# A change to a kernel

A Trainium2 kernel in raw Bass. Each change is traced through the code before it is run; then its result is given, and at the end why.

## The inputs

From the reference program:

~~~python
D_MODEL = 1024
BATCH = 1
SEQ = 512
DEPTH = 2
N_MIXERS = 2
PLE_DIM = 256
ATT_HEADS = 16
ATT_HEAD_DIM = 64
ATT_WIDTH = ATT_HEADS * ATT_HEAD_DIM
QUERY_BLOCK = 128
REC_HEADS = 8
REC_KEY_DIM = 128
REC_VAL_DIM = 128
REC_WIDTH = REC_HEADS * REC_KEY_DIM
REC_VWIDTH = REC_HEADS * REC_VAL_DIM
CHUNK = 64
N_ATT_LAYERS = (DEPTH + 1) // 2
N_REC_LAYERS = DEPTH // 2
EPS = 1e-6
DEPTH_2 = 1
HEAD_DIM = 64
N_HEADS_A = 8
N_HEADS_B = 8
WIDTH_A = N_HEADS_A * HEAD_DIM
WIDTH_B = N_HEADS_B * HEAD_DIM
ROPE_DIM = HEAD_DIM // 4
ROPE_THETA = 500000.0
IDX_HEADS = 8
IDX_DIM = 64
TOPK_MAX = 256
BLOCK_Q = 128
D_FF = 4 * D_MODEL
IN_SPLITS = (WIDTH_A, WIDTH_A, WIDTH_A,
             WIDTH_B, WIDTH_B, WIDTH_B,
             IDX_HEADS * IDX_DIM, IDX_DIM,
             IDX_HEADS,
             D_MODEL, D_MODEL)
IN_COLS = sum(IN_SPLITS)
_drawn_inputs = setup_inputs
def setup_inputs(seed=0):
    out = dict(first_inputs(seed))
    for name, value in second_inputs(seed + 1).items():
        if name != "x":
            out[name + "_2"] = value
    return out
def setup_inputs(seed=0):
    import zlib
    import numpy as np
    out = dict(_drawn_inputs(seed))
    spreads = {}
    factors = {'b_ada_2': 4.807, 'g_post_mix_2': 3.677, 'g_pre_ffn_2': 3.712, 'g_post_ffn_2': 3.82}
    for name, (base, spread) in spreads.items():
        noise = np.random.default_rng([zlib.crc32(name.encode()), seed]).standard_normal(out[name].shape)
        drawn = base * np.exp(spread * noise) if base else spread * noise
        out[name] = __import__('jax').numpy.asarray(drawn.astype(out[name].dtype))
    for name, factor in factors.items():
        out[name] = (out[name] * factor).astype(out[name].dtype)
    return out
~~~

## The kernel

This version passes the check below. Parts that the changes do not touch are left out, as marked.

~~~python
from contextlib import ExitStack
import numpy as np
import concourse.bass as bass
from concourse import mybir
P = 128
T = 512
TT = T // P
D = 1024
KT = D // P
G = 512
HD = 64
NEG = -3.0e38
EPS = 1e-6
TOPK = min(256, T // 4)
# ... lines 15 to 22 left out
F32 = mybir.dt.float32
F32R = mybir.dt.float32r
I32 = mybir.dt.int32
# ... lines 26 to 32 left out
def out_stages(l, extra):
    return [(f"outa{l}", "DDDD", 2, 0, 0), (f"pt{l}", "DD", 0, 0, 0), *extra, (f"outb{l}", "DDDD", 2, 0, 0),
            (f"mid{l}", MID, 2, 0, 0), (f"pg{l}", "A" * 8, 4, 8, 0)]
STAGES = [
    ("tv0", TV, 2, 0, 0), ("v0", "AAAA", 2, 0, 0), ("fl0", "A", 0, 0, 0), ("q0", "A" * 8, 4, 0, 0), ("ka0", "AAAA", 2, 0, 0),
    ("ada_a", "A", 0, 0, 0), ("kb0", "AAAA", 2, 0, 0), ("ada_b", "A", 0, 0, 0), ("g0", "", 4, 0, 0),
    *out_stages(0, [("modt", "A", 0, 0, 0)]),
    ("tv1", TV, 2, 0, 0), ("v1", "AAAA", 2, 0, 0), ("fq1", "A" * 16, 8, 8, 0), ("g1", "", 4, 0, 0), ("at1", "A" * 8, 0, 8, 8),
    *out_stages(1, []),
    ("tv2", TV, 2, 0, 0), ("qi2", "AAAAAAADDDAA", 2, 4, 0), ("vb2", "AAAAAAA" * 4, 2, 0, 0), ("qka2", "A" * 16, 4, 8, 0),
    ("b2", "A" * 8, 4, 0, 0), ("ga2", "", 4, 0, 0), ("gb2", "", 4, 0, 0), ("merge2", "A" * 16, 4, 16, 8),
# ... lines 44 to 52 left out
SLOTS = 3
def stk(i, e, u):
    return 6 * i + 2 * (2 - u) + e + 1
class Chain:
    def __init__(self, eng, sem):
        self.eng, self.sem, self.n = eng, sem, 0
    def mark(self, ins):
        self.n += 1
        ins.then_inc(self.sem, 1)
    def wait(self):
        self.eng.wait_ge(self.sem, self.n)
    def after(self, ins):
        self.mark(ins)
        self.wait()
def build(nc, a):
    ctx = ExitStack()
    with ctx:
        def sb(name, shape, dt=F32):
            return ctx.enter_context(nc.sbuf_tensor(name, shape, dt))
        def sem(name):
            return ctx.enter_context(nc.semaphore(name))
        h = sb("h", [P, TT, D])
        slot, at = {}, {}
        for x in "ABCD":
            at[x] = nc.sbuf_base
            slot[x] = sb(f"slot_{x}", [P, 4096])
        feat = {x: slot[x][:, :].rearrange("p (k t) -> p k t", k=KT) for x in "ABCD"}
        tok = {x: slot[x][:, :].rearrange("p (t d) -> p t d", t=TT) for x in "ABCD"}
        xh, xl = sb("xh", [P, KT, T], F32R), sb("xl", [P, KT, T], F32R)
        y_at = nc.sbuf_base
        yh = sb("yh", [P, KT, T], F32R)
        yl_at = nc.sbuf_base
        yl = sb("yl", [P, KT, T], F32R)
        wk = nc.alloc_sbuf_tensor_at("work_hi", [P, KT, T], F32, offset=y_at)
        wl = nc.alloc_sbuf_tensor_at("work_lo", [P, KT, T], F32, offset=yl_at)
        raw, wh, wlo = [], [], []
        for s in range(SLOTS):
            raw_at = nc.sbuf_base
            raw.append(sb(f"w_raw{s}", [P, 4, G]))
            wlo.append(nc.alloc_sbuf_tensor_at(f"w_lo{s}", [P, 4, G], F32R, offset=raw_at))
            wh.append(sb(f"w_hi{s}", [P, 4, G], F32R))
        beside_h = [x[:, :, :].rearrange("p a (b c) -> p (a b) c", b=2) for x in wh]
        beside_l = [x[:, :, :].rearrange("p a (b c) -> p (a b) c", b=2) for x in wlo]
        beside_r = [x[:, :, :].rearrange("p a (b c) -> p (a b) c", b=2) for x in raw]
        ev = sb("ev", [P, 4, T])
        grow = sb("gain_row", [P, D])
        mask = sb("causal_mask", [P, T])
        ident = sb("ident", [P, P])
        small = sb("small_columns", [P, P])
# ... lines 102 to 106 left out
        lbc = sb("lb_cols", [P, 6, KT])
        stat = sb("stat", [P, 64])
        stat2 = sb("stat2", [P, 32])
        sel_neg = sb("head_select_neg", [P, 16], F32R)
        m8 = sb("max8", [P, 8])
        one = sb("one", [P, 1])
        perm = slot["D"][:, 3072:3200]
        rope = [slot["D"][:, 2048:2560], slot["D"][:, 2560:3072]]
        dup, perm_dup = slot["D"][:, 3200:3328], slot["D"][:, 3328:3456]
        wki = slot["B"][:, 2 * D:3 * D].rearrange("p (k n) -> p k n", k=KT)
        wki_h = nc.alloc_sbuf_tensor_at("w_ki_hi", [P, KT, P], F32R, offset=at["B"] + 12288)
        wki_l = nc.alloc_sbuf_tensor_at("w_ki_lo", [P, KT, P], F32R, offset=at["B"] + 8192)
        ki_raw = feat["A"][:, 7, :]
        idx_r = [feat["B"][:, j, :] for j in range(4)]
        ada_w = [wk[:, 0:4, :], wk[:, 4:8, :], wl[:, 0:4, :]]
        ada_acc = [wl[:, j, :] for j in range(4, 8)] + [ev[:, j, :] for j in range(4)] + [feat["D"][:, j, :] for j in range(4)]
        msum = ev[:, 0, 0:48]
        tok_p = slot["C"][:, 0:1024].rearrange("p (t d) -> p t d", t=TT)
        junk = [slot["C"][:, 2048 + D * j:3072 + D * j] for j in range(2)]
        mod_rows = slot["C"][0:48, 1024:1152]
        p_h = nc.alloc_sbuf_tensor_at("p_hi", [P, 2, T], F32R, offset=at["D"])
        p_l = nc.alloc_sbuf_tensor_at("p_lo", [P, 2, T], F32R, offset=at["D"] + 4096)
        g_row, s_row = slot["B"][:, 0:D], slot["B"][:, D:2 * D]
        g_row3, s_row3 = slot["A"][:, 0:D], slot["A"][:, D:2 * D]
        wfl = slot["B"][:, 3 * D:4 * D].rearrange("p (k n) -> p k n", k=KT)
        wfl_h = nc.alloc_sbuf_tensor_at("w_fl_hi", [P, KT, P], F32R, offset=at["B"] + 4096)
        wfl_l = nc.alloc_sbuf_tensor_at("w_fl_lo", [P, KT, P], F32R, offset=at["B"] + 8192)
        tri, ones, strict, strict_neg = (grow[:, j * P:j * P + P] for j in range(4))
        stk_sp = [[feat["A"][:, 3 * e + u, :] for u in range(3)] for e in range(2)]
# ... lines 136 to 142 stand in the diff
        r_f2 = wk[:, 0:4, :].rearrange("p a (b c) -> p (a b) c", b=2)
        r_tree = wl[:, 0:4, :].rearrange("p a (b c) -> p (a b) c", b=2)
# ... lines 145 to 150 stand in the diff
        top_s = [[ev[:, e, :], ev[:, 2 + e, :], wl[:, 4 + e, :]] for e in range(2)]
        top_p = [[wk[:, 4 + 2 * j + e, :] for j in range(2)] for e in range(2)]
        nmax, esum, rsum = stat[:, 16:24], stat[:, 48:56], stat[:, 56:64]
        ps = ctx.enter_context(nc.psum_tensor("banks", [P, 8, 512], F32))
        w_landed = [sem(f"w_landed{s}") for s in range(SLOTS)]
        w_split, w_ready, w_free = sem("w_split"), sem("w_ready"), sem("w_free")
        bank_full, free = sem("bank_full"), {"A": sem("free_act"), "D": sem("free_dve")}
        ev_free, hi_done = sem("ev_free"), sem("hi_done")
        const_in, late_in = sem("const_in"), sem("late_in")
        dve_self, act_self = sem("dve_self"), sem("act_self")
        stored = sem("stored")
        S = {}
        def sg(name):
            if name not in S:
                S[name] = sem(name)
            return S[name]
        def emptied(n):
            return free[WHO[n]], WHO[:n + 1].count(WHO[n])
        def cols(w, c0, n=G, k0=0, kn=4):
            return w[k0 * P:(k0 + kn) * P, c0:c0 + n].rearrange("(k p) n -> p k n", p=P)
# ... lines 171 to 180 left out
        def _(sp):
# ... lines 182 to 191 left out
            def load_groups(w, n, c0=0):
                for g in range(n):
                    load(cols(w, c0 + g * G))
                    load(cols(w, c0 + g * G, k0=4))
            def load_beside(w, c0):
                for t in range(4):
                    s = slot_of()
                    sp.dma_start(beside_r[s], cols(w, c0 + t * 256, 256, kn=KT)).then_inc(w_landed[s], 16)
# ... lines 200 to 219 left out
            for c0 in (2 * D, 2 * D + G, D, D + G, 0, G):
                load_groups(win1, 1, c0)
# ... lines 222 to 245 left out
        def _(pool):
            for c in range(CHUNKS):
                s, kn = c % SLOTS, rows_of_chunk(c)
                pool.wait_ge(w_split, c + 1)
                for k in range(kn):
                    ins = pool.tensor_tensor(wlo[s][:, k, :], raw[s][:, k, :], wh[s][:, k, :].bitcast(F32), ALU.subtract)
                ins.then_inc(w_ready, 1)
        @block.tensor
        def _(pe):
# ... lines 255 to 259 left out
            def three(out, s, k, act_h, act_l, ak, m, feature_major, start, stop):
                cut = slice(m * P, m * P + P)
                if feature_major:
                    w_h, w_l, x_h, x_l = wh[s][:, k, cut], wlo[s][:, k, cut], act_h[:, ak, :], act_l[:, ak, :]
# ... lines 264 to 266 left out
                w_h, w_l, x_h, x_l = wh[s][:, k, :], wlo[s][:, k, :], act_h[:, ak, cut], act_l[:, ak, cut]
# ... lines 268 to 270 left out
            def group(n, c, feature_major, act_h=xh, act_l=xl, a0=0, chunks=2, kn=4, ready=None, tile_ready=None):
                for ch in range(chunks):
                    pe.wait_ge(w_ready, c + (ch + 1))
                    for m in range(4):
# ... lines 275 to 287 left out
                        elif m == 3:
                            mm.then_inc(w_free, 1)
            def group_by_halves(n, c, act_h, act_l, tile_ready=None):
                for half in range(2):
                    for ch in range(2):
                        if half == 0:
                            pe.wait_ge(w_ready, c + (ch + 1))
                        for m in (2 * half, 2 * half + 1):
# ... lines 296 to 304 left out
                        if half == 1:
                            pe.drain().then_inc(w_free, 1)
            def groups(name, count, kinds, skip=0, **kw):
                n0, c0 = BASE[name][0] + 4 * skip, BASE[name][1] + 2 * skip
                for g in range(count):
                    group(n0 + 4 * g, c0 + 2 * g, kinds, **kw)
# ... lines 311 to 350 left out
            def beside(x, tile, k):
                c = BASE[x][1] + tile // 2
                cut = slice(tile % 2 * P, tile % 2 * P + P)
                if k == 0:
                    pe.wait_ge(sg(x + "_free"), tile + 1)
                    pe.wait_ge(w_ready, c + 1)
                w_h, w_l = beside_h[c % SLOTS][:, k, cut], beside_l[c % SLOTS][:, k, cut]
                pe.matmul(ps[:, 7, :], w_h, xh[:, k, :], start=k == 0, stop=False)
                pe.matmul(ps[:, 7, :], w_h, xl[:, k, :], start=False, stop=False)
                mm = pe.matmul(ps[:, 7, :], w_l, xh[:, k, :], start=False, stop=k == 7)
                if k == 7:
                    mm.then_inc(sg(x + "_full"), 1)
                    if tile % 2:
                        pe.drain().then_inc(w_free, 1)
# ... lines 365 to 367 left out
            def attention(x, pairs, bias, side, probs, turned, q_of, k_of, v_of):
                steps, per = 4 * pairs, pairs // 2
                for t in range(steps + 3):
                    if t < steps:
# ... lines 372 to 376 left out
                        for e in range(2):
                            hs = slice(HD * e, HD * e + HD)
# ... lines 379 to 381 left out
                        if bias:
                            for e in range(2):
                                hs = slice(HD * e, HD * e + HD)
                                pe.matmul(banks[e], sel_neg[hs, 2 * i + e:2 * i + e + 1].broadcast_to([HD, P]), bias_k[hs, 0:kw],
# ... lines 386 to 406 left out
                    if t < steps:
                        for k in SPREAD[per][t % per]:
                            beside(side, t // per, k)
# ... lines 410 to 438 left out
            attention("fox", 8, True, "g0", fox_s, fox_p, lambda i: feat["A"][:, i, :], lambda i: feat["B"][:, i, :],
                      lambda j, hd: tok["C"][:, j, HD * hd:HD * hd + HD])
            def out_and_ple(l):
# ... lines 442 to 454 left out
                groups(f"outb{l}", 1, False, act_h=yh, act_l=yl)
                n0, c0, _, _ = BASE[f"mid{l}"]
                pe.wait_ge(*emptied(BASE[f"pt{l}"][0] + 1))
                for half in range(2):
                    group(n0 + 8 * half, c0 + half, False, act_h=p_h, act_l=p_l, chunks=1, kn=2)
                    for t in (2 * half, 2 * half + 1):
                        turn(n0 + MID_T[t], t, h, (sg(f"post{l}"), t + 1))
                groups(f"pg{l}", 1, False, tile_ready=lambda m: emptied(n0 + MID_T[m] + 1))
                group_by_halves(BASE[f"pg{l}"][0] + 4, BASE[f"pg{l}"][1] + 2, xh, xl)
            out_and_ple(0)
            norm_and_values("tv1", sg("tv1_xn"))
            groups("v1", 1, False)
            groups("fq1", 4, True)
# ... lines 468 to 485 stand in the diff
                            beside("g1", 2 * i + unit // 8, unit % 8)
                if i > 0:
                    pe.wait_ge(sg("rec_out"), 2 * i)
                for e in range(2):
                    pe.wait_ge(sg("kd_ready"), 2 * i + (e + 1))
                    for j in range(TT - 1):
                        mm = pe.transpose(ps[:, 3 + e, j * P:j * P + P], k_[e][:, j * P:j * P + P], ident[:, :])
                    mm.then_inc(sg("kd_turned"), 1)
                for e in range(2):
                    v0 = (2 * i + e) * P
                    pe.wait_ge(sg("kd_copied"), 2 * i + (e + 1))
                    for j in range(TT - 1):
                        cut = slice(j * P, j * P + P)
                        mm = pe.matmul(ps[:, 5 + e, cut], r_kt[e][:, cut], tok["D"][:, j, v0:v0 + P], start=True, stop=True)
# ... lines 500 to 506 stand in the diff
                        if j > 0:
                            pe.wait_ge(sg("state"), 6 * i + (3 * e + j))
                            mm = pe.matmul(ps[:, 3 + e, cut], q_[e][:, cut], r_st[e][j - 1], start=False, stop=True)
                    mm.then_inc(sg("rec_full"), 1)
            pe.wait_ge(sg("g1_free"), 9)
            transposes("at1", tok["D"], (sg("o_normed"), 1))
            out_and_ple(1)
            norm_and_values("tv2", sg("tv2_xn"))
            def permuted(n, m, matrix, src):
                pe.wait_ge(*emptied(m))
                wait_bank(n)
                pe.matmul(bank(n), matrix, src, start=True, stop=True).then_inc(bank_full, 1)
            def rope_group(n, c):
                group(n, c, True)
                for m in range(4):
                    permuted(n + 4 + m, n + m, perm, ev[:, m, :])
# ... lines 523 to 532 left out
            permuted(n + 5, n, perm, ev[:, 0, :])
            permuted(n + 6, n + 1, perm, ev[:, 1, :])
# ... lines 535 to 540 left out
            permuted(n + 10, n + 2, perm, ev[:, 2, :])
            permuted(n + 11, n + 3, perm, ev[:, 3, :])
            n, c, _, _ = BASE["vb2"]
            for m in range(TT):
# ... lines 545 to 557 left out
                for q in range(1, TT):
# ... lines 559 to 561 left out
                    for e in range(2):
                        hs = slice(HD * e, HD * e + HD)
                        pe.matmul(bank(n + 2 * q + e - 1)[:, 0:kw], feat["A"][hs, m, q * P:q * P + P], ki_raw[hs, 0:kw],
                                  start=True, stop=True).then_inc(bank_full, 1)
                n += 7
            n0, c0, u0, _ = BASE["qka2"]
            for g in range(2):
                rope_group(n0 + 8 * g, c0 + 2 * g)
            n0, c0, _, _ = BASE["b2"]
            for g in range(2):
                group(n0 + 4 * g, c0 + 2 * g, True)
# ... lines 573 to 579 left out
            for i in range(4):
                qs, ks = feat["D"][:, i, :], feat["D"][:, 4 + i, :]
                for unit in range(4):
                    beside("gb2", 2 * i, unit)
                for j in reversed(range(TT)):
                    for e in range(2):
                        hs, u = slice(HD * e, HD * e + HD), STK_UNIT[j][0]
                        if i > 0:
                            pe.wait_ge(sg("stk_att"), stk(i - 1, e, u))
                        mm = pe.matmul(unit_bank(e, j, j), ks[hs, j * P:j * P + P], qs[hs, j * P:T], start=True, stop=True)
                        if j < 3:
                            mm.then_inc(sg("stk_z"), 1)
                for unit in range(4, 11):
                    beside("gb2", 2 * i + unit // 8, unit % 8)
                for j in reversed(range(TT)):
                    for e in range(2):
                        hs = slice(HD * e, HD * e + HD)
                        pe.wait_ge(sg("stk_sp"), stk(i, e, STK_UNIT[j][0]))
                        pe.matmul(unit_bank(e, j, j), ks[hs, j * P:j * P + P], qs[hs, j * P:T], start=True, stop=False)
# ... lines 599 to 605 left out
                for unit in range(11, 16):
                    beside("gb2", 2 * i + 1, unit % 8)
                if i > 0:
                    pe.wait_ge(sg("stk_out"), i)
                for j in range(TT):
                    for e in range(2):
                        hs, v0 = slice(HD * e, HD * e + HD), G + i * P + HD * e
                        u, o = STK_UNIT[j]
                        pe.wait_ge(sg("stk_att"), stk(i, e, u))
                        mm = pe.matmul(ps[hs, 6, j * P:T], tok["C"][:, j, v0:v0 + HD], stk_at[e][u][:, o:o + (TT - j) * P],
# ... lines 616 to 619 left out
            n0, c0, _, _ = BASE["merge2"]
            for g in range(4):
                group(n0 + 4 * g, c0 + g, True, act_h=yh, act_l=yl, a0=4 * (g % 2), chunks=1)
# ... lines 623 to 627 left out
            def half_of(half, m, ch):
                cut, s, w = slice(2 * half * P, 2 * half * P + 2 * P), (c + ch) % SLOTS, slice(m * P, m * P + P)
                out = bank(n0 + 8 + m)[:, cut]
                for k in range(4):
                    pe.matmul(out, wh[s][:, k, w], xh[:, 4 * ch + k, cut], start=ch == 0 and k == 0, stop=False)
                    pe.matmul(out, wh[s][:, k, w], xl[:, 4 * ch + k, cut], start=False, stop=False)
                    mm = pe.matmul(out, wlo[s][:, k, w], xh[:, 4 * ch + k, cut], start=False, stop=ch == 1 and k == 3)
# ... lines 635 to 659 left out
        def _(act):
            A = Chain(act, act_self)
            highs = [0]
            def high(c):
# ... lines 664 to 668 left out
                act.activation(wh[s][:, 0:kn, :], raw[s][:, 0:kn, :], ACT.Copy).then_inc(w_split, 1)
            def high_after(name, d=0):
                high(BASE[name][1] + d + 2)
            def empty(n, dst, func=ACT.Copy, **kw):
                act.wait_ge(bank_full, n + 1)
                act.activation(dst, ps[:, n % 8, :], func, **kw).then_inc(free["A"], 1)
            def empty_to_ev(n, u, func=ACT.Copy, **kw):
                act.wait_ge(ev_free, u + 1)
                empty(n, ev[:, u % 4, :], func, **kw)
            squares = []
            def square(name, src, total, to=None):
# ... lines 680 to 682 left out
                to = (junk[j % 2] if to is None else to)[:, 0:src.shape[1]]
# ... lines 684 to 694 left out
            def turned(name, n, t):
                for b in range(2):
                    act.wait_ge(bank_full, n + b + 1)
                    act.activation(xh[:, 4 * b:4 * b + 4, t * P:t * P + P], ps[:, (n + b) % 8, :].rearrange("p (k c) -> p k c", k=4),
                                   ACT.Copy).then_inc(sg(name + "_hi"), 1)
# ... lines 700 to 725 left out
            def out_and_ple(l):
# ... lines 727 to 739 left out
                for k in range(2):
                    act.wait_ge(bank_full, n + k + 1)
                    act.activation(p_h[:, k, :], ps[:, (n + k) % 8, :], ACT.Copy).then_inc(sg(f"pt{l}_hi"), 1)
                if l == 0:
                    n = BASE["modt"][0]
                    act.wait_ge(bank_full, n + 1)
                    act.activation(mod_rows, ps[0:48, n % 8, 0:P], ACT.Copy).then_inc(free["A"], 1)
# ... lines 747 to 756 left out
                for half in range(2):
                    for m in range(TT):
                        empty(n0 + 8 * half + m, token_dst("A", half)(m))
                    high_after(f"mid{l}", half)
                    for t in (2 * half, 2 * half + 1):
# ... lines 762 to 774 left out
                def square_of_half(m):
                    half, t = divmod(m, 4)
                    act.wait_ge(sg(f"pg{l}_h"), m + 1)
                    c = (28 if half else 8) + t
                    square(name, h[:, t, half * G:half * G + G], stat[:, c:c + 1])
# ... lines 780 to 799 left out
            def beside(x, tile, dst):
                act.wait_ge(sg(x + "_full"), tile + 1)
                act.activation(dst, ps[:, 7, :], ACT.Copy).then_inc(sg(x + "_free"), 1)
            def attention(x, pairs, side, probs, turned, emptied):
                steps, per = 4 * pairs, pairs // 2
                for t in range(steps + 2):
# ... lines 806 to 815 left out
                    if t >= 2:
                        b = t - 2
                        kw = (b % 4 + 1) * P
                        for e in range(2):
# ... lines 820 to 822 left out
                            act.activation(turned[e][b % 2][:, 0:kw], ps[:, 4 + e, 0:kw], ACT.Copy).then_inc(sg(x + "_evac"), 1)
            def gate_of_fox(tile):
                g, th = feat["A"][:, tile, :], feat["B"][:, tile, :]
                act.wait_ge(sg("g0_full"), tile + 1)
                act.activation(g, ps[:, 7, :], ACT.Copy, scale=0.5).then_inc(sg("g0_free"), 1)
                act.wait_ge(sg("g0_free"), tile + 2)
                act.activation(th, g, ACT.Tanh).then_inc(sg("g0_tanh"), 1)
            act.dma_start(ident[:, :], a["c_ident"]).then_inc(const_in, 16)
# ... lines 831 to 833 left out
            act.dma_start(mask[:, :], a["c_mask"]).then_inc(late_in, 16)
            act.dma_start(grow[:, :], a["norm_post"][0].partition_broadcast(P)).then_inc(sg("grow0"), 16)
            act.wait_ge(const_in, 48)
            A.after(act.activation(stat[:, 40:48], c_col, ACT.Silu))
            act.sem_inc(sg("c_silu"), 1)
            act.preload_act_table_set("sqrt_and_others")
            for t in range(TT):
                act.wait_ge(sg(f"x_in{t}"), 16)
                square("tv0", h[:, t, :], stat[:, 8 + t:9 + t], to=tok["A"][:, t, :])
# ... lines 843 to 854 left out
            A.after(act.activation(feat["B"][:, 7, :], feat["B"][:, 6, :], ACT.Abs))
            A.after(act.activation(feat["B"][:, 7, :], feat["B"][:, 7, :], ACT.Exp, scale=-1.0))
            act.activation(feat["B"][:, 7, :], feat["B"][:, 7, :], ACT.Ln, bias=1.0).then_inc(sg("fl_ln"), 1)
            empty_groups("q0", 2, lambda m: feat["A"][:, m, :], scale=HD ** -0.5)
            act.wait_ge(sg("fox_bias"), 1)
            empty_groups("ka0", 1, lambda m: feat["B"][:, m, :])
            for name, c0, c1 in (("ada_a", 0, 32), ("ada_b", 32, 48)):
                n = BASE[name][0]
                act.wait_ge(bank_full, n + 1)
                act.activation(msum[:, c0:c1], ps[:, n % 8, c0:c1], ACT.Copy).then_inc(free["A"], 1)
                if c0 == 0:
                    empty_groups("kb0", 1, lambda m: feat["B"][:, 4 + m, :])
            act.sem_inc(sg("g0_free"), 1)
            attention("fox", 8, "g0", fox_s, fox_p, gate_of_fox)
            act.wait_ge(sg("lb_sub"), 1)
            act.activation(lbc[:, 3:5, :], lbc[:, 3:5, :], ACT.Exp).then_inc(sg("lb_exp"), 1)
            out_and_ple(0)
            empty_groups("v1", 1, lambda m: tok["D"][:, m, G:D])
            n0, _, u0, _ = BASE["fq1"]
            for m in range(8):
                if m % 4 == 0:
                    high_after("fq1", m // 2)
                empty_to_ev(n0 + m, u0 + m, ACT.Sigmoid)
                if m % 4 == 3:
                    high_after("fq1", m // 2)
# ... lines 880 to 889 stand in the diff
                    act.activation(r_kt[e], ps[:, 3 + e, 0:384], ACT.Copy).then_inc(sg("kd_copied"), 1)
                for e in range(2):
                    act.wait_ge(sg("rec_full"), 2 * i + (e + 3))
                    for j in range(TT):
                        act.activation(r_junk[:, (4 * e + j) % 2 * P:(4 * e + j) % 2 * P + P], ps[:, 3 + e, j * P:j * P + P],
                                       ACT.Square, accum_out=stat2[:, i * 8 + 4 * e + j:i * 8 + 4 * e + j + 1])\
                           .then_inc(sg("junk"), 1)
                        act.wait_ge(sg("junk"), 8 * i + (4 * e + j + 1))
                    act.activation(tok["D"][:, :, (2 * i + e) * P:(2 * i + e + 1) * P],
                                   ps[:, 3 + e, :].rearrange("p (t d) -> p t d", t=TT), ACT.Copy).then_inc(sg("rec_out"), 1)
            gated("at1", gate1, scale=ocol[:, 0:1])
            out_and_ple(1)
            act.dma_start(rope[0], a["c_cos"]).then_inc(sg("rope_in"), 16)
            act.dma_start(rope[1], a["c_sin"]).then_inc(sg("rope_in"), 16)
            act.dma_start(slot["D"][:, 3072:3456], a["c_perm"]).then_inc(sg("rope_in"), 16)
# ... lines 905 to 918 left out
            for m, b in enumerate((5, 6, 10, 11)):
                empty(n + b, feat["A"][:, m, :])
            n = BASE["vb2"][0]
            for m in range(TT):
# ... lines 923 to 925 left out
                for j in range(6):
# ... lines 927 to 931 left out
                    act.activation(idx_r[b % 4][:, 0:kw], ps[:, (n + 7 * m + j + 1) % 8, 0:kw], ACT.Relu).then_inc(free["A"], 1)
# ... lines 933 to 940 left out
            act.sem_inc(sg("ga2_free"), 1)
            attention("top", 4, "ga2", top_s, top_p, lambda tile: beside(
                "ga2", tile, feat["A"][:, tile, :] if tile < 2 else feat["B"][:, GATE_A[tile], :]))
            for k in range(KT):
                src = feat["A"][:, GATE_A.index(k), :] if GATE_A.index(k) < 2 else feat["B"][:, k, :]
# ... lines 946 to 993 left out
            for half in range(2):
                for m in (2 * half, 2 * half + 1):
                    square_of_bank("outb2", BASE["outb2"][0] + m, stat[:, 4 + m:5 + m])
                    root("outb2", stat[:, 12 + m:13 + m], stat[:, 4 + m:5 + m], stat[:, m:m + 1])
                if half == 0:
# ... lines 999 to 1026 left out
            for m in range(8):
                half, t = divmod(m, 4)
                act.wait_ge(*emptied(n + m))
                square("post3", tok["B"][:, t, half * G:half * G + G], stat[:, 4 * half + t:4 * half + t + 1])
# ... lines 1031 to 1037 left out
        def _(dve):
            V = Chain(dve, dve_self)
            dve.sem_inc(ev_free, 4)
# ... lines 1041 to 1052 left out
            def inverse_roots(dst, x, minus_half, y2):
                V.mark(dve.tensor_scalar(minus_half, x, -0.5, None, ALU.mult))
                V.after(dve.tensor_scalar(dst.bitcast(I32), x.bitcast(I32), -0.5, float(0x5F3759DF), ALU.mult, ALU.add))
# ... lines 1056 to 1059 left out
            def unit_rows(name, t, g, s=None):
# ... lines 1061 to 1064 left out
                dve.sem_inc(sg(name + "_xn"), 1)
# ... lines 1066 to 1075 left out
            def gain_of_second_half(l, m):
                n = BASE[f"outb{l}"][0] + m
                dve.wait_ge(sg(f"outb{l}_squared"), m + 1)
                V.mark(dve.tensor_tensor(tok["B"][:, m, G:D], ps[:, n % 8, :], grow[:, G:D], ALU.mult))
                dve.wait_ge(sg(f"outb{l}_root"), m + 1)
                V.wait()
# ... lines 1082 to 1089 left out
            def gated(name, gate):
                n0, _, u0, s0 = BASE[name]
                for m in range(8):
                    dve.wait_ge(sg(name + "_silu"), m + 1)
                    dve.wait_ge(*emptied(n0 + m))
                    e = ev[:, (u0 + m) % 4, :]
                    V.after(dve.tensor_tensor(e, e, gate(m), ALU.mult))
                    split_tile(e, s0 + m, Y, m).then_inc(ev_free, 1)
            def out_and_ple(l):
# ... lines 1099 to 1110 left out
                def add_gated(m):
                    half, t = divmod(m, 4)
                    dve.wait_ge(*emptied(n0 + m))
                    e = ev[:, (u0 + m) % 4, :]
                    hh = h[:, t, half * G:half * G + G]
                    V.after(dve.tensor_tensor(e, e, tok["A"][:, t, half * G:half * G + G], ALU.mult))
                    V.after(dve.tensor_tensor(hh, hh, e, ALU.add))
                    dve.sem_inc(ev_free, 1)
                    dve.sem_inc(sg(f"pg{l}_h"), 1)
# ... lines 1120 to 1126 left out
                if l:
# ... lines 1128 to 1130 left out
                    dve.sem_inc(sg("ki_split"), 1)
# ... lines 1132 to 1173 left out
            def gated_output_of_fox(i):
                g, w = feat["A"][:, i, :], feat["B"][:, i, :]
# ... lines 1176 to 1179 left out
                dve.sem_inc(sg("fox_out"), 1)
# ... lines 1181 to 1186 left out
            def modulation():
                dve.wait_ge(sg("c_silu"), 1)
                for n in range(12):
                    acc = ada_acc[n]
                    for c in (2 * n, 2 * n + 1):
# ... lines 1192 to 1199 left out
                        dve.sem_inc(sg("ada_used"), 1)
                    dve.sem_inc(sg("ada_acc"), 1)
# ... lines 1202 to 1210 left out
                dve.sem_inc(sg("mod_ready"), 1)
            def forget_bias():
# ... lines 1213 to 1222 left out
                dve.sem_inc(sg("fox_bias"), 1)
# ... lines 1224 to 1237 left out
            dve.sem_inc(sg("fl_split"), 1)
# ... lines 1239 to 1254 left out
            V.after(dve.tensor_scalar(lbc[:, 5, :], lbc[:, 0, :], -1.0, None, ALU.mult))
            n0, _, u0, _ = BASE["fq1"]
            for m in range(8):
                dve.wait_ge(*emptied(n0 + m))
                e = ev[:, (u0 + m) % 4, :]
                V.mark(dve.tensor_scalar(feat["B"][:, m, :], e, lbc[:, 0, m:m + 1], lbc[:, 1, m:m + 1], ALU.mult, ALU.add))
                V.after(dve.tensor_scalar(feat["C"][:, m, :], e, lbc[:, 5, m:m + 1], lbc[:, 0, m:m + 1], ALU.mult, ALU.add))
                dve.sem_inc(ev_free, 1)
                below = feat["B"][:, m, :]
                for w in (2, 4, 8, 16, 32, 64, 128):
                    pairs_ = below.rearrange("p (n c) -> p n c", c=2)
                    out = r_f2[:, m, :] if w == 2 else r_tree[:, m, TREE[w]:TREE[w] + T // w]
                    V.after(dve.tensor_tensor(out.unsqueeze(2), pairs_[:, :, 0:1], pairs_[:, :, 1:2], ALU.mult))
# ... lines 1268 to 1276 stand in the diff
                    dve.wait_ge(sg("lev_used"), 16 * i + (2 * s + e - 1))
                    if s == 1:
                        V.after(dve.tensor_tensor(q_[e], q_[e], feat["B"][:, 2 * i + e, :], ALU.mult))
                        dve.sem_inc(sg("lev_qk"), 1)
                        return
# ... lines 1282 to 1305 stand in the diff
                        u = ps[:, 5 + e, j * P:j * P + P]
                        if j == 0:
                            V.after(dve.tensor_copy(r_st[e][0], u))
                        else:
                            V.after(dve.scalar_tensor_tensor(out=r_st[e][j], in0=r_st[e][j - 1],
                                                             scalar=r_tree[:, 2 * i + e, TREE[128] + j:TREE[128] + j + 1],
                                                             in1=u, op0=ALU.mult, op1=ALU.add))
                        dve.sem_inc(sg("state"), 1)
            dve.wait_ge(sg("rec_out"), 8)
            root = wk[:, 0, 0:32]
            V.after(dve.tensor_scalar(stat2[:, 0:32], stat2[:, 0:32], 1.0 / P, EPS, ALU.mult, ALU.add))
            inverse_roots(root, stat2[:, 0:32], wk[:, 0, 32:64], wk[:, 0, 64:96])
            o4 = slot["D"][:, :].rearrange("p (t h d) -> p t h d", t=TT, h=8)
            r4 = root.rearrange("p (h t) -> p t h", t=TT)
            for t in range(TT):
                V.after(dve.tensor_tensor(o4[:, t], o4[:, t], r4[:, t, :].unsqueeze(2).broadcast_to([P, 8, P]), ALU.mult))
            dve.sem_inc(sg("o_normed"), 1)
            gated("at1", gate1)
            out_and_ple(1)
            dve.wait_ge(sg("rope_in"), 48)
            def rope_tile(n, u, dst):
                dve.wait_ge(*emptied(n))
                e = ev[:, u % 4, :]
                V.mark(dve.tensor_tensor(dst, dst, rope[1], ALU.mult))
                V.mark(dve.tensor_tensor(e, e, rope[0], ALU.mult))
                V.wait()
                V.after(dve.tensor_tensor(dst, dst, e, ALU.add))
                dve.sem_inc(ev_free, 1)
            n, _, u, _ = BASE["qi2"]
            ki_sin, turned = feat["A"][:, 4, :], ps[:, (n + 9) % 8, :].rearrange("p (t c) -> p t c", t=TT)
            dve.wait_ge(bank_full, n + 10)
            V.mark(dve.tensor_tensor(ki_raw, ps[:, (n + 7) % 8, :], rope[0], ALU.mult))
            V.mark(dve.tensor_tensor(ki_sin, ps[:, (n + 8) % 8, :], rope[1], ALU.mult))
            V.after(dve.tensor_scalar(stat2[:, 0:32].rearrange("p (t h) -> p t h", t=TT), turned[:, :, 64:72], ISCALE, None, ALU.mult))
            dve.sem_inc(free["D"], 3)
            V.after(dve.tensor_tensor(ki_raw, ki_raw, ki_sin, ALU.add))
            dve.sem_inc(sg("ki_ready"), 1)
            def index_sums(m):
                for j in range(6):
# ... lines 1345 to 1352 left out
                    dve.sem_inc(sg("idx_acc"), 1)
            for m, b in enumerate((5, 6, 10, 11)):
                rope_tile(n + b, u + m, feat["A"][:, m, :])
# ... lines 1356 to 1358 left out
            tw, eq = slot["A"][:, 0:512], slot["A"][:, 512:1024]
# ... lines 1360 to 1387 left out
            dve.sem_inc(sg("gb2_free"), 1)
            def diagonals(x, u):
                return x.rearrange("p (a c) -> p a c", a=2)[:, :, 0:P] if u == 2 else x[:, 0:P].unsqueeze(1)
            def each(mask_, u):
                return mask_.unsqueeze(1).broadcast_to([P, 2 if u == 2 else 1, P])
            for i in range(4):
                dve.wait_ge(sg("gb2_full"), 2 * i + 1)
                dve.tensor_copy(ev[:, 0, :] if i == 0 else feat["D"][:, i - 1, :], ps[:, 7, :]).then_inc(sg("gb2_free"), 1)
                units = [(e, u) for u in (2, 1, 0) for e in range(2)]
                for e, u in units:
# ... lines 1398 to 1402 left out
                    dve.sem_inc(sg("stk_sp"), 1)
# ... lines 1404 to 1407 left out
                if i == 3:
                    for j in range(2):
                        dve.tensor_copy(feat["D"][:, 3 + 4 * j, :], ev[:, j, :]).then_inc(sg("gb2_moved"), 1)
                dve.wait_ge(sg("gb2_full"), 2 * i + 2)
                dve.tensor_copy(ev[:, 1, :] if i == 0 else feat["D"][:, i + 3, :], ps[:, 7, :]).then_inc(sg("gb2_free"), 1)
# ... lines 1413 to 1417 left out
            for g in range(4):
                for m in range(4):
# ... lines 1420 to 1422 left out
                    e, ya = ev[:, (u0 + 4 * g + m) % 4, :], feat["B"][:, GATE_A[k], :]
# ... lines 1424 to 1430 left out
                    dve.sem_inc(ev_free, 1)
# ... lines 1432 to 1448 left out
            def squared_relu(n, u, s, i):
                for m in range(4):
                    dve.wait_ge(*emptied(n + m))
                    e = ev[:, (u + m) % 4, :]
# ... lines 1453 to 1474 left out
                V.after(dve.tensor_tensor(tok["D"][:, t, 0:G], tok["B"][:, t, 0:G], grow[:, 0:G], ALU.mult))
            for t in range(TT):
                m = 4 + t
                y = tok["B"][:, t, G:D]
                dve.wait_ge(bank_full, n + m + 1)
                dve.tensor_tensor(y, y, ps[:, (n + m) % 8, :], ALU.add).then_inc(free["D"], 1)
                dve.wait_ge(*emptied(n + m))
                V.mark(dve.tensor_tensor(tok["D"][:, t, G:D], y, grow[:, G:D], ALU.mult))
                dve.wait_ge(sg("post3_root"), t + 1)
                V.after(dve.reciprocal(stat[:, 12 + t:13 + t], stat[:, 12 + t:13 + t]))
                dve.scalar_tensor_tensor(out=h[:, t, :], in0=tok["D"][:, t, :], scalar=stat[:, 12 + t:13 + t], in1=h[:, t, :],
                                         op0=ALU.mult, op1=ALU.add).then_inc(sg("final"), 1)
def constants():
# ... lines 1488 to 1499 stand in the diff
    freq = np.float32(500000.0) ** (-np.arange(0, 16, 2, dtype=np.float32) / np.float32(16))
    ang = pos[:, None] * freq[None, :].astype(np.float32)
    cos, sin = np.cos(ang).astype(np.float32), np.sin(ang).astype(np.float32)
    fcos, fsin, perm = np.ones((P, T), np.float32), np.zeros((P, T), np.float32), np.zeros((P, 3, P), np.float32)
    for base in (0, 64):
        for f in range(8):
            fcos[base + f] = fcos[base + 8 + f] = cos[:, f]
            fsin[base + f], fsin[base + 8 + f] = -sin[:, f], sin[:, f]
            perm[base + 8 + f, 0, base + f] = perm[base + f, 0, base + 8 + f] = 1.0
# ... lines 1509 to 1515 stand in the diff
    return np.asarray(v, np.float32).reshape(-1, P).T
def packed(x):
    sel, b_f, w_f = np.zeros((P, 16), np.float32), np.zeros(P, np.float32), np.zeros((D, P), np.float32)
    for r in range(0, P, 32):
        sel[r:r + 16] = np.eye(16, dtype=np.float32)
        b_f[r:r + 16] = x["att_b_f"][0]
        w_f[:, r:r + 16] = x["att_w_in"][0][:, 4 * D:4 * D + 16]
    parts = [x["b_ada_2"][0], x["c_2"][0], x["g_pre_mix_2"][0], x["g_post_mix_2"][0], x["g_pre_ffn_2"][0], x["g_post_ffn_2"][0],
             x["rec_lb"], x["rec_out_norm"][0], b_f]
    small = np.concatenate([columns(v) for v in parts] + [sel, np.full((P, 6), EPS, np.float32)], axis=1)
    w_f = w_f.reshape(KT, P, P).transpose(1, 0, 2).reshape(P, KT * P)
    w_ki = np.zeros((D, P), np.float32)
    w_ki[:, 0:72] = x["w_in_2"][0][:, 7 * G:7 * G + 72]
    w_ki = w_ki.reshape(KT, P, P).transpose(1, 0, 2).reshape(P, KT * P)
    return {"c_small": np.ascontiguousarray(small), "c_w_fl": np.ascontiguousarray(w_f), "c_w_ki": np.ascontiguousarray(w_ki)}
INPUTS = ["x", "p", "norm_pre", "norm_post", "att_w_in", "att_w_out", "rec_w_in", "rec_w_out", "ple_w_proj", "ple_w_gate",
          "w_ada_2", "w_in_2", "w_up_a_2", "w_up_b_2", "w_out_2", "w_ff1_2", "w_ff2_2"]
def kernel(**inputs):
# ... lines 1534 to 1536 left out
    arrays = {name: np.ascontiguousarray(inputs[name]) for name in INPUTS}
    arrays.update(constants())
    arrays.update(packed({name: np.asarray(x) for name, x in inputs.items()}))
    aps = {name: nc.dram_tensor(name + "_dram", x.shape, mybir.dt.from_np(x.dtype), kind="ExternalInput").ap()
           for name, x in arrays.items()}
    aps["out"] = nc.dram_tensor("out_dram", (1, T, D), F32, kind="ExternalOutput").ap()
# ... lines 1543 to 1545 left out
~~~

## The check

Each version is built for the chip and then run in the instruction-level simulator with its race detector on. The run must end, and the outputs must be finite and agree with the reference within bounds. A version can fail by a data race, a semaphore race, a deadlock, NaN or inf, wrong values, a read of memory that it has not written, or a refusal by the build. The simulator fills memory that was never written with NaN and refuses most reads of bytes that still belong to an earlier tile.

## Change 1, to the kernel above

~~~diff
--- before.py
+++ after.py
@@ -136,7 +136,7 @@
         stk_at = [[feat["A"][:, 6, :], feat["A"][:, 7, :], slot["C"][:, 0:G]],
                   [slot["C"][:, j * D:j * D + G] for j in (1, 2, 3)]]
         isc = slot["A"][:, 2048:3328]
-        level = ev[:, 0:2, :].rearrange("p a (l s) -> p (a l) s", l=4).bitcast(I32)
+        level = ev[:, 0, 0:192].rearrange("p (l s) -> p l s", l=6).bitcast(I32)
         r_sc = [wk[:, 4 + e, :] for e in range(2)]
         def gate1(tile):
             return wk[:, 6 + tile, :] if tile < 2 else feat["A"][:, tile - 2, :]
@@ -145,6 +145,8 @@
         r_kt = [wl[:, 4 + e, 0:384] for e in range(2)]
         r_st = [[wl[:, 4 + e, 384:512]] + [wl[:, 6, (2 * e + j) * P:(2 * e + j + 1) * P] for j in range(2)] for e in range(2)]
         r_junk = wl[:, 7, 0:2 * P]
+        r_near = [wl[:, 7, (2 + e) * P:(3 + e) * P] for e in range(2)]
+        slots = nc.alloc_sbuf_tensor_at("slots_abcd", [P, 4 * 4096], F32, offset=at["A"])
         bias_k = nc.alloc_sbuf_tensor_at("bias_k", [P, T], F32R, offset=at["D"] + 2048 * 4)
         fox_s = [[ev[:, e, :], ev[:, 2 + e, :], feat["D"][:, 5 + e, :]] for e in range(2)]
         fox_p = [[feat["D"][:, 2 * j + e, :] for j in range(2)] for e in range(2)]
@@ -468,18 +470,23 @@
             all_banks_free("at1")
             pe.sem_inc(sg("rec_full"), 2)
             pe.wait_ge(sg("f_ready"), KT)
-            pe.wait_ge(sg("lev_kept"), 2)
+            pe.wait_ge(sg("r_cleared"), 1)
             for i in range(4):
                 q_, k_ = [feat["A"][:, 2 * i + e, :] for e in range(2)], [feat["C"][:, 2 * i + e, :] for e in range(2)]
                 for s in range(8):
                     for e in range(2):
                         if s > 0:
                             pe.wait_ge(sg("lev_qk"), 14 * i + (2 * s + e - 1))
-                        if s > 0 or i > 0:
-                            pe.wait_ge(sg("lev_kept"), 16 * i + (2 * s + e + 1))
+                        if 0 < s < 7:
+                            pe.wait_ge(sg("lev_kept"), 12 * i + (2 * s + e - 1))
+                        elif s == 7 or i > 0:
+                            pe.wait_ge(sg("far_kept"), 4 * i + (e + 1 if s == 7 else e - 1))
+                        w = max(32, 1 << s - 1) if s else 32
                         for j in range(TT):
-                            cut = slice(j * P, j * P + P)
-                            mm = pe.matmul(ps[:, e, cut], k_[e][:, cut], q_[e][:, cut], start=True, stop=True)
+                            for b in range(0, P, w if s < 6 else 2 * w):
+                                ks, qs = j * P + b, j * P + b + (w if s > 5 else 0)
+                                mm = pe.matmul(ps[b:b + w, e, j * w:j * w + w], k_[e][:, ks:ks + w], q_[e][:, qs:qs + w],
+                                               start=True, stop=True)
                         mm.then_inc(sg("lev_used"), 1)
                         u = 2 * s + e
                         for unit in [u] if u < 8 else [] if u == 8 else [u - 1] if u < 15 else [14, 15]:
@@ -500,7 +507,8 @@
                     mm.then_inc(sg("state_add"), 1)
                 for e in range(2):
                     v0 = (2 * i + e) * P
-                    pe.wait_ge(sg("lev_kept"), 16 * i + (e + 17))
+                    pe.wait_ge(sg("near_out"), 2 * i + (e + 1))
+                    pe.wait_ge(sg("far_kept"), 4 * i + (e + 3))
                     for j in range(TT):
                         cut = slice(j * P, j * P + P)
                         mm = pe.matmul(ps[:, 3 + e, cut], r_sc[e][:, cut], tok["D"][:, j, v0:v0 + P], start=True, stop=j == 0)
@@ -880,10 +888,27 @@
             empty_groups("fq1", 2, lambda m: feat["A"][:, m, :], skip=8)
             act.sem_inc(sg("g1_free"), 1)
             act.wait_ge(sg("f_ready"), KT)
-            act.dma_start(ev[:, 0:2, :], a["c_levels"].rearrange("p (a s) -> p a s", a=2)).then_inc(sg("level_in"), 16)
+            act.dma_start(ev[:, 0, 0:192], a["c_levels"]).then_inc(sg("level_in"), 16)
+            def chunked(x, rows, c0, w):
+                return x[rows, :].rearrange("p (j c) -> p j c", j=TT)[:, :, c0:c0 + w]
+            def far(i, e, s):
+                w = 1 << s - 1
+                act.wait_ge(sg("lev_used"), 16 * i + (2 * s + e + 1))
+                for b in range(0, P, 2 * w):
+                    ins = act.activation(chunked(r_sc[e], slice(b, b + w), b + w, w), chunked(ps[:, e, 0:TT * w], slice(b, b + w), 0, w), ACT.Copy)
+                ins.then_inc(sg("far_kept"), 1)
+            act.wait_ge(sg("r_cleared"), 1)
             for i in range(4):
-                for m in range(2):
-                    beside("g1", 2 * i + m, gate1(2 * i + m))
+                beside("g1", 2 * i, gate1(2 * i))
+                for e in range(2):
+                    act.wait_ge(sg("lev_kept"), 12 * i + (e + 11))
+                    for b in range(0, P, 32):
+                        ins = act.activation(chunked(r_sc[e], slice(b, b + 32), b, 32), chunked(r_near[e], slice(b, b + 32), 0, 32), ACT.Copy)
+                    ins.then_inc(sg("near_out"), 1)
+                for s in (6, 7):
+                    for e in range(2):
+                        far(i, e, s)
+                beside("g1", 2 * i + 1, gate1(2 * i + 1))
                 high_after("g1", i)
                 for e in range(2):
                     act.wait_ge(sg("kd_turned"), 2 * i + (e + 1))
@@ -1268,9 +1293,10 @@
                     below = out
                 dve.sem_inc(sg("f_ready"), 1)
             dve.wait_ge(sg("level_in"), 16)
-            V.mark(dve.memset(r_sc[0], 0.0))
-            V.after(dve.memset(r_sc[1], 0.0))
-            dve.sem_inc(sg("lev_kept"), 2)
+            for x in (*r_sc, *r_near):
+                V.mark(dve.memset(x, 0.0))
+            V.wait()
+            dve.sem_inc(sg("r_cleared"), 1)
             for i in range(4):
                 q_, k_ = [feat["A"][:, 2 * i + e, :] for e in range(2)], [feat["C"][:, 2 * i + e, :] for e in range(2)]
                 def decay(e, s):
@@ -1282,24 +1308,24 @@
                     half = 1 << (s - 2)
                     f = (feat["B"][:, 2 * i + e, :] if half == 1 else r_f2[:, 2 * i + e, :] if half == 2 else
                          r_tree[:, 2 * i + e, TREE[half]:TREE[half] + T // half])
-                    f = f.rearrange("p (n c) -> p n c", c=2)
-                    q, k = (x[e].rearrange("p (n c) -> p n c", c=2 * half) for x in (q_, k_))
-                    lo, hi, shape = slice(0, half), slice(half, 2 * half), [P, T // (2 * half), half]
-                    V.mark(dve.tensor_tensor(q[:, :, hi], q[:, :, hi], f[:, :, 0:1].broadcast_to(shape), ALU.mult))
-                    V.after(dve.tensor_tensor(k[:, :, lo], k[:, :, lo], f[:, :, 1:2].broadcast_to(shape), ALU.mult))
+                    n = T // (2 * half)
+                    x = bass.AP(slots[:, :].tensor, (2 * i + e) * T + half, [[4 * 4096, P], [2 * 4096 - half, 2], [2 * half, n], [1, half]])
+                    f = bass.AP(f.tensor, f.offset, [f.ap[0], [1, 2], [2, n], [0, half]])
+                    V.after(dve.tensor_tensor(x, x, f, ALU.mult))
                     dve.sem_inc(sg("lev_qk" if s < 8 else "kd_ready"), 1)
                 def keep(e, s):
                     dve.wait_ge(sg("lev_used"), 16 * i + (2 * s + e + 1))
-                    if s == 0:
-                        dve.wait_ge(sg("rec_full"), 2 * i + (e + 1))
-                    V.after(dve.copy_predicated(r_sc[e].rearrange("p (n c) -> p n c", c=P),
-                                                level[:, s:s + 1, :].broadcast_to([P, TT, P]),
-                                                ps[:, e, :].rearrange("p (n c) -> p n c", c=P)))
+                    if s == 0 and i > 0:
+                        dve.wait_ge(sg("near_out"), 2 * (i - 1) + (e + 1))
+                    V.after(dve.copy_predicated(r_near[e].rearrange("p (n c) -> p n c", c=32),
+                                                level[:, s:s + 1, :].broadcast_to([P, TT, 32]),
+                                                ps[:, e, 0:P].rearrange("p (n c) -> p n c", c=32)))
                     dve.sem_inc(sg("lev_kept"), 1)
                 for s in range(1, 9):
                     for e in range(2):
                         decay(e, s)
-                        keep(e, s - 1)
+                        if s < 7:
+                            keep(e, s - 1)
                 for e in range(2):
                     dve.wait_ge(sg("state_add"), 2 * i + (e + 1))
                     for j in range(TT - 1):
@@ -1488,12 +1514,13 @@
     i = np.arange(P)
     causal = np.zeros((P, T), np.float32)
     causal[:, 384:] = np.where(i[None, :] > i[:, None], NEG, 0.0)
-    s, t = i[:, None], i[None, :]
-    levels = np.zeros((P, 8, P), np.float32)
-    for l in range(1, 8):
+    s, t = i[:, None] % 32, i[None, :32]
+    levels = np.zeros((P, 6, 32), np.float32)
+    for l in range(1, 6):
         half = 1 << (l - 1)
         levels[:, l] = (s // (2 * half) == t // (2 * half)) & (s % (2 * half) < half) & (t % (2 * half) >= half)
     levels[:, 0] = s == t
+    s, t = i[:, None], i[None, :]
     stick = np.concatenate([-(s >= t).astype(np.float32), -np.ones((P, P), np.float32), (s < t).astype(np.float32),
                             np.where(s < t, 0.0, NEG).astype(np.float32)], axis=1)
     pos = np.arange(T, dtype=np.float32)
@@ -1509,7 +1536,7 @@
             perm[8 + f, 2, base + f] = perm[f, 2, base + 8 + f] = 1.0
         perm[:HD, 1, base:base + HD] = np.eye(HD, dtype=np.float32)
     return {
-        "c_ident": np.eye(P, dtype=np.float32), "c_mask": causal, "c_levels": levels.reshape(P, 8 * P),
+        "c_ident": np.eye(P, dtype=np.float32), "c_mask": causal, "c_levels": levels.reshape(P, 192),
         "c_stick": stick, "c_cos": fcos, "c_sin": fsin, "c_perm": perm.reshape(P, 3 * P),
     }
 def columns(v):
~~~

### Trace

1. Hunks in order.
- `level` shrinks to `ev[:, 0, 0:192]`, six levels of 32.
- `r_near` is new in `wl[:, 7, 256:512]`; `slots` is a view at `at["A"]` over A to D.
- PE writes score blocks into banks 0/1 and waits on `r_cleared`, `lev_kept` (12 per i) and `far_kept`.
- PE's output loop waits `near_out` and `far_kept`.
- ACT gets the level DMA, `far`, the near copies, and a split `beside`.
- DVE gets four memsets, a fused decay, and `keep` into `r_near` for s below 6.
- `constants()` makes `[P, 6, 32]` levels, 192 columns.

2. Memory. `r_junk` is `wl[:, 7, 0:256]` and `r_near` takes 256:384 and 384:512, so they are disjoint. `r_kt` and part of `r_st` lie in `wl` rows 4 and 5, the rest of `r_st` in row 6, the trees in rows 0 to 3. Could the memset of `wl` row 7 meet a PE read of `yl` from `outb0`? DVE has already passed `emptied(n0 + m)` for fq1, whose matmuls follow `outb0` on PE, and matmuls complete in program order. After the loop DVE reuses the Y space behind `rec_out` 8, which ACT raises after its last near copy. Both uses are ordered.

3. `slots` addressing. A, B, C, D are allocated consecutively at 4096 floats each, so C begins at 8192. For i=1, e=0, s=4: half=4, n=64, start 1024+4; the second outer index adds 8192-4 and gives C row 2 at column 0. That is the upper half of each q pair and the lower half of each k pair, as in the removed code. The f pattern `[[1, 2], [2, n], [0, half]]` gives f[2n'] to q and f[2n'+1] to k, also as removed. At s=2 half is 1, n 256 (f has 512); at s=8 half is 64, n 4 (f has 8). Bounds hold. Each operand has three free dimensions beside the partition, and the Trainium skill's page on DVE scalar operands and state names this layout as three 3-D patterns. Step 8192-half fits 16 bits. All operands start at partition 0.

4. Does the fused pattern touch anything between A and C? Its named elements are only row 2i+e of A and of C; PE at that moment may read row 2i+1-e, and ACT writes gates to A rows of i-1. No named byte coincides. `lev_used` 16i+2s+e-1 orders the update after the matmul of s-1.

5. Matmul shapes. `w = max(32, 1 << s - 1)` gives 32 for s=0..6 and 64 for s=7. For s=0..5, b is 0, 32, 64, 96; output is `ps[b:b+32, e, j*32:+32]`, keys and queries both at j*128+b. Four j fill columns 0:128 over all partitions. For s=6, b is 0 and 64, queries shifted by 32. For s=7, b=0 only, output partitions 0:64, columns 0:256. Is an output at partition 96 legal? The TensorE page allows start partitions 0/32/64/96, and width 32 fits there; every matmul uses all 128 rows, so distinct column tiles share the bank legally. No group accumulates, so `start=True` clearing bits costs nothing.

6. Values. Levels 1 to 5 have 2*half at most 32, so their pairs lie inside 32-blocks; the mask with `i % 32` repeats per block and matches `ps[:, e, 0:P]` viewed as four by 32. Level 6 pairs rows b:b+32 with columns b+32:b+64; `far` writes exactly that. Level 7 is rows 0:64 to columns 64:128, also as written. The near copy fills the diagonal 32-blocks. The remaining lower blocks keep the memset zero. Inside `r_near` the masked-out positions stay zero from the memset and the written positions are the same every i. The full triangle is covered.

7. Counts.
- `lev_kept`: keep(e,s) is number 12i+2s+e+1. PE at s waits 12i+2s+e-1, which is keep(e,s-1). At i=0, s=1, e=0 it waits 1; at i=3, s=6, e=1 it waits 48. ACT waits 12i+e+11, which is keep(e,5).
- `far_kept`: the order per i is (6,0),(6,1),(7,0),(7,1). PE at s=7 waits 4i+e+1, far(e,6). At s=0 of i=1 it waits 3 or 4, far(e,7) of i=0. The output waits 4i+e+3.
- `near_out`: DVE at i=1 waits e+1, the i=0 copy. PE waits 2i+e+1.
- `lev_used` stays 16 per i; `far` waits 16i+2s+e+1, so 13, 14, 15, 16 at i=0. All agree, and each semaphore has a single incrementing engine.

8. The removed `rec_full` wait in `keep` guarded `r_sc` against PE's previous reads. Who guards now? ACT writes `r_sc`, and at the end of iteration i-1 ACT itself waits `rec_full` 2i+1 and 2i+2 before its squares. The guard moved with the writer. The first ACT write follows `r_cleared`, and DVE raises that only after `V.wait()`. `near_out` and `far_kept` sit on the last activation of each loop; ACT's queue is strict FIFO, and the partial copies go to disjoint elements.

9. Bank conflicts. Bank e is read by DVE only after mm(s), s below 6, and PE rewrites after the keep. mm(6) waits keep(e,5), so ACT's `far` read of s=6 finds DVE gone; mm(7) waits that read. PE's next s=0 waits far(e,7). The other e uses the other bank. Bank 7 still passes by `g1_free`.

10. Could ACT's new order deadlock? At i, ACT takes `g1_full` 2i+1, raised at u=7 (s=3, e=1). PE's tile 2i+1 starts at u=9 and needs `g1_free` 2i+2, just given. PE at s=5 proceeds on DVE alone; keep(0,5) and keep(1,5) follow and free ACT's near copies. mm(6,0) and mm(6,1) need only DVE; ACT's far copies then free mm(7,0), mm(7,1). Units 14 and 15 come at u=15, then `g1_full` 2i+2, then ACT's second `beside`. `high_after("g1", i)` prepares chunk i+2 and keeps its place at the end, while PE's tiles in i use chunk i. DVE's keep(e,0) at i+1 waits near copies already done. No cycle.

11. Level data. The DMA and source are both 128 by 192; DVE waits `level_in` 16 before use. ACT reaches fq1's `f_ready` KT first, so ev slot 0 is no longer read. Later ACT writes to ev in `at1` follow its wait on `lev_kept` 48, the last mask read. Unseen: the body of `high` and ACT's `gated`, both untouched.

12. Weighing. No fault was met in addresses, counts, order or coverage. The riskiest new access is ACT's write of `r_sc` without DVE's old guard, closed by `act.wait_ge(sg("rec_full"), 2 * i + (e + 3))`; the next is the hand-built A-to-C pattern, whose elements match the removed slices. The residual doubt is a builder rule on these patterns or 32-wide outputs. The forecast is a pass.

Verdict before the run: it passes the check (chance of passing: 86 in 100).

### Result

The version read memory that it had not written, or went out of bounds.

~~~text
RuntimeError: Attempt to read data for sbuf tensor slots_abcd_60 (id: 43) accessed memory that's potentially conflicting with
  - slot_A (line 71, 
~~~

## Trying a fix

The message says that a read through `slots_abcd` meets bytes that belong to `slot_A`; the text is cut after "line 71,". Change 1 lays `slots` over A to D as a second tensor. The q rows in `feat["A"]` and k rows in `feat["C"]` are written through `slot_A` and `slot_C`, and `decay` then reads them in `dve.tensor_tensor(x, x, f, ALU.mult)` with `x` built on `slots[:, :].tensor`. The addresses are right; the owner is not. `work_hi` and `p_hi` are different: they read back what was written through them. Moving only this read would not do, because PE reads q and k through the slots after `decay` writes them. A repair that keeps the fused update has to give all these accesses one tensor. Allocating `slots` first and making each `slot[x]` a slice of it does so and keeps the fused update.

~~~diff
--- before.py
+++ after.py
@@ -74,7 +74,9 @@
         h = sb("h", [P, TT, D])
         slot, at = {}, {}
-        for x in "ABCD":
-            at[x] = nc.sbuf_base
-            slot[x] = sb(f"slot_{x}", [P, 4096])
+        slots_at = nc.sbuf_base
+        slots = sb("slots_abcd", [P, 4 * 4096])
+        for j, x in enumerate("ABCD"):
+            at[x] = slots_at + 4 * 4096 * j
+            slot[x] = slots[:, 4096 * j:4096 * (j + 1)]
         feat = {x: slot[x][:, :].rearrange("p (k t) -> p k t", k=KT) for x in "ABCD"}
         tok = {x: slot[x][:, :].rearrange("p (t d) -> p t d", t=TT) for x in "ABCD"}
@@ -147,5 +149,4 @@
         r_junk = wl[:, 7, 0:2 * P]
         r_near = [wl[:, 7, (2 + e) * P:(3 + e) * P] for e in range(2)]
-        slots = nc.alloc_sbuf_tensor_at("slots_abcd", [P, 4 * 4096], F32, offset=at["A"])
         bias_k = nc.alloc_sbuf_tensor_at("bias_k", [P, T], F32R, offset=at["D"] + 2048 * 4)
         fox_s = [[ev[:, e, :], ev[:, 2 + e, :], feat["D"][:, 5 + e, :]] for e in range(2)]
~~~

Rows written through `feat`, updated through `x` and read by PE now share one tensor. Each slot is 16384 bytes, so the offsets in `at` and the space total stay as they were, and the partition step `4 * 4096` is now the tensor's own row. Two risks remain: a left-out line may need `slot[x]` to be a tensor and not a slice, and the race detector may treat the A-to-C pattern as one span. Both seem less likely than a pass. Chance of passing: 80 in 100.

The patched version passed the check.

The run confirms that one tensor over A to D satisfies the ownership check; the patched version was not run on a chip. The order and the bytes named by the accesses stay as change 1 had them, so the patch mends the declaration and quiets the check while the program does the same. It gives up nothing of the change. The two risks in the forecast did not show. Neither hunk was tested alone.

## Why change 1 failed

The rule comes from the check's own statement: most reads of bytes that still belong to an earlier tile, here another tensor, are refused. Before change 1, `decay` took its operands as slices of `q_` and `k_`, which are rows of `feat["A"]` and `feat["C"]`, so writer and reader shared a tensor.

Only the checker objects. The pattern names the bytes of the removed slices, given that the four slots are adjacent. `lev_used`, `lev_qk`, `kd_ready` and `V.after` order the accesses. The failing version on a chip: not run.

The trace in hindsight. Step 3 went wrong. It checked `slots` only as arithmetic ("Bounds hold") and never asked through which tensor those bytes had been written. Step 1 had prepared the mistake by calling `slots` a view over A to D, although `alloc_sbuf_tensor_at` makes a separate tensor with its own name. The printed code held the answer: the queries come from `empty_groups("fq1", 2, lambda m: feat["A"][:, m, :], skip=8)`, and no printed line writes through `slots` before `decay` reads `x`. The check had also stated the refusal in advance.

Step 12 called the hand-built A-to-C pattern the second riskiest access and closed it because its "elements match the removed slices", which answers a different question. The residual doubt named a builder rule, not the simulator's ownership rule.

The semaphore values, matmul shapes, level coverage and bank order in steps 5 to 10 hold, and the patched version keeps all of that code. The trace named no second fault, and the run showed none.

To carry over. When a change adds an `alloc_sbuf_tensor_at` alias over a live buffer, check for each read, through the alias or through the tensor beneath it, that the bytes were last written through that same tensor. Matching addresses and sound semaphores do not satisfy this simulator.
